# A change to a kernel

A Trainium2 kernel in raw Bass. Each change is traced through the code before it is run; then its result is given, and at the end why.

## The inputs

From the reference program:

~~~python
D_MODEL = 1024
BATCH = 1
SEQ = 512
DEPTH = 1
MIX_WIDTH = D_MODEL
MOBA_HEADS = 4
MOBA_WIDTH = MIX_WIDTH // 4
MOBA_DH = MOBA_WIDTH // MOBA_HEADS
MOBA_BLOCK = 256
MOBA_TOPK = 3
MOBA_Q_CHUNK = 16
MLSTM_HEADS = 4
MLSTM_WIDTH = MIX_WIDTH // 2
MLSTM_DV = MLSTM_WIDTH // MLSTM_HEADS
MLSTM_DQK = MLSTM_DV // 2
MLSTM_CHUNK = 64
MLSTM_CONV = 4
NSA_HEADS = 4
NSA_WIDTH = MIX_WIDTH - MOBA_WIDTH - MLSTM_WIDTH
NSA_DH = NSA_WIDTH // NSA_HEADS
NSA_CMP_LEN = 32
NSA_CMP_STRIDE = 16
NSA_CMP_HIDDEN = 256
NSA_SEL_BLOCK = 64
NSA_TOPN = 8
NSA_WINDOW = 512
NSA_Q_CHUNK = 64
D_FF = 4 * D_MODEL
NORM_EPS = 1e-6
NEG_INF = -1e30
IN_SPLITS = (
    MOBA_WIDTH, MOBA_WIDTH, MOBA_WIDTH,
    MLSTM_HEADS * MLSTM_DQK, MLSTM_HEADS * MLSTM_DQK,
    MLSTM_WIDTH, MLSTM_WIDTH,
    MLSTM_HEADS, MLSTM_HEADS,
    NSA_WIDTH,
    NSA_DH, NSA_DH, NSA_DH, NSA_DH, NSA_DH, NSA_DH,
    3 * NSA_HEADS,
)
D_IN = sum(IN_SPLITS)
kernel_name = 'hybrid_moba_mlstm_nsa_trunk'
def setup_inputs(seed: int = 0) -> dict:
    key = jax.random.key(seed)
    ks = jax.random.split(key, 14)
    f32 = jnp.float32
    def normal(k, shape, scale):
        return jax.random.normal(k, shape, f32) * scale
    qk_width = 2 * MLSTM_HEADS * MLSTM_DQK
    i_bias = normal(ks[5], (DEPTH, MLSTM_HEADS), 0.1)
    f_bias = jnp.linspace(3.0, 6.0, MLSTM_HEADS, dtype=f32)[None, :] + normal(ks[6], (DEPTH, MLSTM_HEADS), 0.1)
    return {
        'x': normal(ks[0], (BATCH, SEQ, D_MODEL), 1.0),
        'norm_g': 1.0 + normal(ks[1], (DEPTH, 4, D_MODEL), 0.02),
        'w_in': normal(ks[2], (DEPTH, D_MODEL, D_IN), D_MODEL ** -0.5),
        'mlstm_conv_w': normal(ks[3], (DEPTH, MLSTM_CONV, qk_width), MLSTM_CONV ** -0.5),
        'mlstm_conv_b': normal(ks[4], (DEPTH, qk_width), 0.02),
        'mlstm_gate_b': jnp.stack([i_bias, f_bias], axis=1),
        'nsa_cmp_pe': normal(ks[7], (DEPTH, 2, NSA_CMP_LEN, NSA_DH), 0.02),
        'nsa_cmp_w1': normal(ks[8], (DEPTH, 2, NSA_CMP_LEN * NSA_DH, NSA_CMP_HIDDEN), (NSA_CMP_LEN * NSA_DH) ** -0.5),
        'nsa_cmp_w2': normal(ks[9], (DEPTH, 2, NSA_CMP_HIDDEN, NSA_DH), NSA_CMP_HIDDEN ** -0.5),
        'head_g': 1.0 + normal(ks[10], (DEPTH, MIX_WIDTH), 0.02),
        'w_out': normal(ks[11], (DEPTH, MIX_WIDTH, D_MODEL), MIX_WIDTH ** -0.5),
        'w_mlp1': normal(ks[12], (DEPTH, D_MODEL, D_FF), D_MODEL ** -0.5),
        'w_mlp2': normal(ks[13], (DEPTH, D_FF, D_MODEL), D_FF ** -0.5),
    }
def setup_inputs(seed=0):
    import zlib
    import numpy as np
    out = dict(_drawn_inputs(seed))
    spreads = {}
    factors = {'mlstm_conv_b': 7.032, 'nsa_cmp_pe': 5.116, 'head_g': 3.844}
    for name, (base, spread) in spreads.items():
        noise = np.random.default_rng([zlib.crc32(name.encode()), seed]).standard_normal(out[name].shape)
        drawn = base * np.exp(spread * noise) if base else spread * noise
        out[name] = jnp.asarray(drawn.astype(out[name].dtype))
    for name, factor in factors.items():
        out[name] = (out[name] * factor).astype(out[name].dtype)
    return out
~~~

## The kernel

This version passes the check below. Parts that the changes do not touch are left out, as marked.

~~~python
from contextlib import ExitStack
import concourse.bass as bass
from concourse import mybir
ALU = mybir.AluOpType
ACT = mybir.ActivationFunctionType
AX = mybir.AxisListType
F32 = mybir.dt.float32
F32R = mybir.dt.float32r
BF16 = mybir.dt.bfloat16
I32 = mybir.dt.int32
P = 128
SEQ = 512
D = 1024
NT = SEQ // P
NC = D // P
DH = 64
DV = 128
# ... lines 18 to 21 left out
CMP_STRIDE, CMP_LEN, CMP_HID = 16, 32, 256
NCMP = (SEQ - CMP_LEN) // CMP_STRIDE + 1
NP_ = NCMP + 1
MQ, MK, MV, LQ, LK, LV, LO, LI, LF, NQ, KC, VC, KSL, VSL, KWN, VWN, NG, DIN = (
    0, 256, 512, 768, 1024, 1280, 1792, 2304, 2308, 2312, 2568, 2632, 2696, 2760, 2824, 2888, 2952, 2964)
BV, BS, BW, BG, BI, BF, BN = 0, 256, 320, 384, 396, 400, 404
CHUNK = 2048
RAW = 2
C_LV, C_B, C_LQ, C_LK, C_LO, C_KVS, C_NQ, C_MQ, C_MK, C_CMP, C_WO, C_MLP = 0, 2, 4, 5, 6, 8, 9, 10, 11, 12, 16, 20
FB = 4
NB = FF // P // FB
J_LV, J_B, J_CONV, J_LO, J_LI, J_LF, J_KV, J_KS, J_NQ, J_GC, J_MQ, J_MK, J_H = (
    0, 4, 8, 12, 16, 17, 18, 19, 20, 22, 23, 27, 31)
# ... lines 35 to 45 stand in the diff
CHUNK_ORDER = [*range(C_MQ), C_CMP + 2, C_CMP + 3, *range(C_MQ, C_CMP + 2), *range(C_WO, C_MLP)]
# ... lines 47 to 81 left out
SLOT = {s: n for n, s in enumerate(SLOTS)}
# ... lines 83 to 93 left out
def raw_slot(c):
# ... lines 95 to 101 stand in the diff
        cursor = [base]
        def at(name, shape, dt, offset):
            return nc.alloc_sbuf_tensor_at(name, shape, dt, offset=offset)
        def put(name, shape, dt):
            size = 2 if dt == BF16 else 4
            for d in shape[1:]:
                size *= d
            size = (size + 63) // 64 * 64
            cursor[0] += size
            return at(name, shape, dt, cursor[0] - size)
        raw = [put(f"raw{r}", [P, CHUNK], F32) for r in range(RAW)]
# ... lines 113 to 115 left out
        xT_h = put("xT_h", [P, NC, SEQ], F32R)
        xT_l = put("xT_l", [P, NC, SEQ], F32R)
# ... lines 118 to 123 left out
        xres = put("xres", [P, NT, D], F32)
        gain_a = put("gain_a", [P, D], F32)
        ident = put("ident", [P, P], F32)
        zero1 = put("zero1", [P, 1], F32)
        eps1 = put("eps1", [P, 1], F32)
        stat = put("stat", [P, 256], F32)
        o_dead = cursor[0]
        identb = put("identb", [P, P], BF16)
# ... lines 132 to 140 stand in the diff
        peT = put("peT", [P, CMP_LEN], F32)
        junkb = put("junkb", [P, DV], F32)
        wide = put("wide", [P, 48], F32)
# ... lines 144 to 149 left out
        gel = put("gel", [P, 2, 2 * NP_], F32)
        gelr = put("gelr", [P, 2, HEADS, NP_], F32)
        o_cg = cursor[0]
# ... lines 153 to 159 stand in the diff
        ring_l.append(at("ring_l3", [P, CHUNK], F32R, o_a + 8320))
        y = at("y", [P, NT, D], F32, o_a + 16512)
        o_m = o_a + 32896
        mqT = at("mqT", [P, 2, SEQ], F32, o_m)
        mkT = at("mkT", [P, 2, SEQ], F32, o_m + 4096)
        nqT = at("nqT", [P, 2, SEQ], F32, o_m + 8192)
# ... lines 166 to 168 left out
        kselT = at("kselT", [P, SEQ], F32, o_m + 12288)
        kwinT = at("kwinT", [P, SEQ], F32, o_m + 14336)
        zB = at("zB", [P, NT, BN], F32, o_m + 16384)
        hid = at("hid", [P, NT, HEADS, DV + 1], F32, o_m + 22848)
        mq_st = at("mq_st", [P, HEADS, SEQ], F32R, o_m + 22848)
        o_p = o_m + 31104
        probs = at("probs", [P, 3, SEQ], F32, o_p)
# ... lines 176 to 186 stand in the diff
        work = at("work", [P, SEQ], F32, o_p + 8192)
        ysq = at("ysq", [P, SEQ], F32, o_p + 10240)
        junk = at("junk", [P, D], F32, o_p + 8192)
# ... lines 190 to 213 left out
        ps = ctx.enter_context(nc.psum_tensor("ps", [P, 8, 512], F32))
        SS_X, SS_ML, SS_NSA, SS_MB, SS_O, SS_X1, SS_Y = 0, 4, 20, 36, 52, 56, 60
        R_X, R_ML, R_NSA, R_MB, R_O, R_X1, R_Y = 68, 72, 88, 104, 120, 124, 128
# ... lines 217 to 231 left out
        def sem(name):
# ... lines 233 to 244 stand in the diff
        nq_hi, nq_lo_ready, nk_hi, nk_lo_ready = (sem(n) for n in ("nq_hi", "nq_lo_ready", "nk_hi", "nk_lo_ready"))
# ... lines 246 to 249 left out
        stored = sem("stored")
# ... lines 251 to 262 stand in the diff
        conv_lin, conv_acc, conv_sig = sem("conv_lin"), sem("conv_acc"), sem("conv_sig")
        silu_done = sem("silu_done")
        blk_ready = sem("blk_ready")
        ks_ready, fold_ready = sem("ks_ready"), sem("fold_ready")
# ... lines 267 to 292 left out
        def reads(n):
            return (read_v if READER[n] == "v" else read_a), READER[:n + 1].count(READER[n])
# ... lines 295 to 307 left out
            return (up_done, s[1] + 1) if s[0] == "up" else (down_done, PER_STRASSEN * s[1] + 2 * (s[2] + 1))
# ... lines 309 to 314 stand in the diff
            if n == 0:
                return lo_first, len(SHARED) + 1
            return (sum_lo, SUMS.index(n) + 1) if by_sums(n) else (lo_done, SLOT0 + POOL_SLOTS.index(n) + 1)
# ... lines 318 to 336 left out
        def chunk_parts(c):
            def kn(lo, n, k0=0, kn_=NC):
                return w_in[0, k0 * P:(k0 + kn_) * P, lo:lo + n].rearrange("(k p) n -> p k n", p=P)
            if c in (C_B, C_B + 1):
                k0 = 4 * (c - C_B)
# ... lines 342 to 363 left out
        def grid(t, c):
            n = chunk_parts(c)[0]
            return t[:, 0:size(c)].rearrange("p (k n) -> p k n", n=n)
        block = ctx.enter_context(nc.Block())
        @block.sync
        def _(sp):
            def load_chunk(c):
                if c == C_CMP + 2:
                    sp.wait_ge(silu_done, 4)
                elif c == C_CMP + 3:
                    pass
                elif C_WO <= c < C_WO + RAW:
                    sp.wait_ge(cmp_used, c - C_WO + 1)
                elif c >= RAW:
                    sp.wait_ge(lo_done, split_no(c - RAW) + 1)
                    if c - RAW in SHARED and raw_slot(c) < RAW:
                        sp.wait_ge(lo_first, SHARED.index(c - RAW) + 1)
                    if c == 2:
                        sp.wait_ge(first_used, 1)
                    if c == 3:
                        sp.wait_ge(job_done, J_LV + 1)
                view = grid(raw[raw_slot(c)], c)
                parts = chunk_parts(c)[1]
                k0 = 0
                for j, ((n0, n), src) in enumerate(parts):
                    if C_CMP <= c < C_WO:
                        dst = view[DH * j:DH * j + DH, :, :]
                    elif C_WO <= c:
                        kk = src.shape[1]
                        dst = view[:, k0:k0 + kk, :]
                        k0 += kk
# ... lines 395 to 427 stand in the diff
                        p, m = divmod(h, 2)
# ... lines 429 to 439 left out
            def load_down(b):
# ... lines 441 to 446 left out
                src = w2[0, 512 * b:512 * b + 512, :].rearrange("(q f p) n -> p q f n", q=2, f=2)
# ... lines 448 to 612 left out
        def _(act):
            def high_half(c):
                act.wait_ge(raw_in[c % RAW], raw_full(c))
                if c == C_WO + 2:
                    act.wait_ge(ml_p, 2 * NT)
                if c == C_WO + 3:
                    act.wait_ge(ml_o, len(ML_UNITS))
                elif c >= 3:
                    act.wait_ge(*released(ring_previous(c)))
                n, r = size(c), ring_slot(c)
                nc.scalar.activation(ring_h[r][:, 0:n], raw[c % RAW][:, 0:n], ACT.Copy).then_inc(hi_done, 1)
# ... lines 624 to 628 left out
            def x_root(t):
                act.wait_ge(x_in[t], 16)
                nc.scalar.activation(junk[:], xres[:, t, :], ACT.Square,
                                     accum_out=stat[:, SS_X + t:SS_X + t + 1]).then_inc(x_sq, 1)
# ... lines 633 to 681 stand in the diff
                act.wait_ge(conv_acc, n + 1)
                nc.scalar.activation(sig[:, n % 2, :], qkT[:, n, :], ACT.Sigmoid).then_inc(conv_sig, 1)
# ... lines 684 to 690 left out
            act.wait_ge(*reads(J_B + NT - 1))
            nc.scalar.activation(gt[:], zB[:, :, BG:BG + 12], ACT.Sigmoid).then_inc(gates_ready, 1)
# ... lines 693 to 699 stand in the diff
            act.wait_ge(lf_step, 1)
# ... lines 701 to 732 stand in the diff
            act.wait_ge(gcol_ready, 1)
            for h in range(HEADS):
                if h == 2:
                    act.wait_ge(job_done, J_MK + 2)
# ... lines 737 to 743 stand in the diff
                for j in range(NT):
                    last = nc.scalar.activation(decay(h, slice(j, NT), j),
                                                ps[:, J_MB[h] % 8, j * P:SEQ].rearrange("p (i t) -> p i t", t=P),
                                                ACT.Exp, scale=-1.0, bias=gcol[:, j, h:h + 1])
                last.then_inc(read_a, 1)
                act.wait_ge(read_a, reads(J_MB[h])[1])
                nc.scalar.activation(zero1[:], zero1[:], ACT.Copy).then_inc(w_exp, 1)
# ... lines 751 to 768 left out
            def moba_high(n):
# ... lines 770 to 772 left out
                if kind == "k":
                    if h == 0:
                        act.wait_ge(cs_done, 1)
                        act.wait_ge(read_v, reads(J_MK + 1)[1])
                    if h == 2:
                        act.wait_ge(co_done, 2)
                    nc.scalar.activation(mk_st[p][r, m, :], mkT[r, p, :], ACT.Copy).then_inc(mk_hi, 1)
# ... lines 780 to 786 stand in the diff
                    ml_evict(u - 1)
                if u == 1:
                    act.wait_ge(gelu_arg, 1)
                    nc.scalar.activation(cg[:, 3], cg[:, 2], ACT.Exp, scale=-1.5957691216057308).then_inc(gelu_exp, 1)
                if u == 3:
                    act.wait_ge(kv_cmp, 1)
                    nc.scalar.activation(kcT[:], ps[:, 4, 0:NP_], ACT.Copy).then_inc(kc_ready, 1)
# ... lines 794 to 1012 left out
        def _(dve):
# ... lines 1014 to 1033 left out
            def rsqrt1(ss, r, root, n, squared, count, offset=-0.5 * EPS):
# ... lines 1035 to 1038 left out
                link(nc.vector.reciprocal(yv, stat[:, root:root + 1]))
# ... lines 1040 to 1113 stand in the diff
                        qkT[:, n, back:SEQ], ps[:, (J_CONV + n) % 8, 0:SEQ - back],
                        cols[:, 4 * (3 - back) + n:4 * (3 - back) + n + 1], qkT[:, n, back:SEQ], ALU.mult, ALU.add)
                    if back < 3:
                        link(ins)
                    else:
                        ins.then_inc(read_v, 1)
                dve.wait_ge(read_v, reads(J_CONV + n)[1])
# ... lines 1121 to 1129 left out
            dve.wait_ge(job_done, J_LI + 1)
            nc.vector.scalar_tensor_tensor(g_row[:, 1, :], ps[0:HEADS, J_LI % 8, :], gb[:, 0:1], g_row[:, 0, :],
                                           ALU.add, ALU.subtract).then_inc(read_v, 1)
# ... lines 1133 to 1138 stand in the diff
            dve.wait_ge(job_done, J_GC + 1)
            nc.vector.tensor_copy(m_split[:, 0, :], g_row[:, 2, :]).then_inc(m_ready, 1)
# ... lines 1141 to 1148 stand in the diff
            dve.wait_ge(job_done, J_H + 1)
            for j in range(2):
                last = nc.vector.tensor_copy(hsb[:, j, :], ps[:, CMP_BANK[j], 0:CMP_HID])
            last.then_inc(read_v, 1)
            dve.wait_ge(job_done, J_H + 2)
            nc.vector.tensor_copy(cg[:, 0], ps[:, HT_BANK, 0:4 * NP_].rearrange("p (t n) -> p t n", t=2)).then_inc(read_v, 1)
# ... lines 1155 to 1523 left out
            n0, n1, held = parts[1]
# ... lines 1525 to 1534 left out
        def _(pe):
            def mm3(o, sh, sl, mh, ml, start, stop):
                nc.tensor.matmul(o, sh, mh, start=start, stop=False)
                nc.tensor.matmul(o, sh, ml, start=False, stop=False)
                return nc.tensor.matmul(o, sl, mh, start=False, stop=stop)
            def bank_free(n):
                if n >= 8:
                    pe.wait_ge(*reads(n - 8))
            def chunk(c):
                pe.wait_ge(lo_done, split_no(c) + 1)
                if c in SHARED:
# ... lines 1546 to 1558 stand in the diff
                    nc.tensor.matmul(ps[:, 0, :], ident[:], four, start=True, stop=True)
            def first_group():
                pe.wait_ge(consts, 2)
# ... lines 1562 to 1618 stand in the diff
                    for t in range(NT):
                        if q == 0:
                            bank_free(j0 + t)
                        for k in range(4):
                            kk = 4 * q + k
                            last = mm3(ps[:, (j0 + t) % 8, 0:n], xT_h[:, kk, t * P:(t + 1) * P], xT_l[:, kk, t * P:(t + 1) * P],
                                       wh[:, k, :], wl[:, k, :], kk == 0, kk == NC - 1)
                        if q == 1:
                            last.then_inc(job_done, 1)
                        elif t == NT - 1:
                            last.then_inc(part_used, 1)
            def feature_group(j0, c):
# ... lines 1631 to 1638 stand in the diff
                    last.then_inc(job_done, 1)
            first_group()
# ... lines 1641 to 1650 stand in the diff
            pe.wait_ge(*reads(J_B + NT - 1))
            for job, b0 in ((J_LI, BI), (J_LF, BF)):
# ... lines 1653 to 1655 left out
                last.then_inc(job_done, 1)
# ... lines 1657 to 1665 left out
            def spread(h):
# ... lines 1667 to 1670 left out
                nc.tensor.matmul(ps[:, J_MB[h] % 8, :], sel[:, h, :], m_split[:, 1, :], start=False, stop=True).then_inc(job_done, 1)
# ... lines 1672 to 1676 left out
            spread(3)
# ... lines 1678 to 1683 stand in the diff
                pe.wait_ge(raw_in[raw_slot(c)], raw_full(c))
                w = grid(raw[raw_slot(c)], c)
# ... lines 1686 to 1942 left out
            def down_last():
                slots = [mlp_slot(SLOT["down", LAST, j]) for j in range(4)]
                pe.wait_ge(al_ready, 2 * LAST + FB)
                for t in range(NT):
# ... lines 1947 to 1949 left out
                    for n0, n1 in pieces:
# ... lines 1951 to 1956 left out
                        for f in range(FB):
                            wh, wl = slots[2 * e + f // 2]
# ... lines 1959 to 1969 left out
            for b in range(LAST):
# ... lines 1971 to 1974 left out
                if b < LAST - 1:
# ... lines 1976 to 1991 stand in the diff
    build(nc, *args, o)
    r = run_bass_kernel_spmd(nc, [arrays], core_ids=[0])
    return r.results[0]["out_0"]
~~~

## The check

Each version is built for the chip and then run in the instruction-level simulator with its race detector on. The run must end, and the outputs must be finite and agree with the reference within bounds. A version can fail by a data race, a semaphore race, a deadlock, NaN or inf, wrong values, a read of memory that it has not written, or a refusal by the build. The simulator fills memory that was never written with NaN and refuses most reads of bytes that still belong to an earlier tile.

## Change 1, to the kernel above

~~~diff
--- before.py
+++ after.py
@@ -35,11 +35,11 @@
 J_MB = (25, 26, 29, 30)
 NJOB = 33
 HT_BANK = 4
-PARAM_BANK = 3
-X_BANK = [4, 2, 6, 6]
+G_BANK = 3
+X_BANK = [6, 4, 6, 4]
 X_ORDER = [1, 2, 3, 0]
 ROW_BANK = 3
-READER = "vvvv" "vvvv" "vvvv" "aaaa" "v" "v" "a" "a" "aa" "a" "aa" "aa" "vv" "aa" "vv"
+READER = "vvvv" "vvvv" "vvvv" "aaaa" "v" "v" "v" "v" "vv" "a" "vv" "aa" "vv" "aa" "vv"
 K_ORDER = [2, 3, 4, 5, 6, 7, 0, 1]
 PAIRS = [("sel", 0), ("sel", 1), ("win", 0), ("win", 1), ("moba", 0), ("moba", 1)]
 SHARED = ()
@@ -95,7 +95,7 @@
     return {C_CMP + 2: 2, C_CMP + 3: 3}.get(c, c % RAW)
 def split_no(c):
     return c if c < C_CMP else c - (C_WO - C_CMP)
-def build(nc, x, norm_g, w_in, conv_w, conv_b, gate_b, cmp_pe, cmp_w1, cmp_w2, head_g, w_out, w1, w2, out):
+def build(nc, x, norm_g, w_in, gate_b, cmp_w1, cmp_w2, w_out, w1, w2, x_turned, col_params, pe_turned, out):
     ctx = ExitStack()
     with ctx:
         base = (nc.sbuf_base + 63) // 64 * 64
@@ -132,9 +132,7 @@
         mask_s = put("mask_s", [P, P], BF16)
         mask_c = put("mask_c", [P, NT, 2, NP_], BF16)
         vis = put("vis", [P, NT], F32)
-        rows = put("rows", [28, P], F32)
         cols = put("cols", [P, 28], F32)
-        pe_rows = put("pe_rows", [CMP_LEN, P], F32)
         gb = put("gb", [HEADS, 2], F32)
         w2k = put("w2k", [P, 2, 2, DH], F32)
         w2v = put("w2v", [P, 2, DH], F32)
@@ -153,7 +151,7 @@
         cg = put("cg", [P, 4, 2, 2 * NP_], F32)
         hsb = at("hsb", [P, 2, CMP_HID], F32, o_cg)
         sel = at("sel", [HEADS, HEADS, P], F32R, o_cg)
-        o_a = cursor[0]
+        cursor[0] = o_a = max(cursor[0], o_dead + 8192)
         lv1 = at("lv1", [P, NT, HEADS, DV + 1], F32, o_a)
         qkT = at("qkT", [P, 4, SEQ], F32, o_a + 8320)
         ring_h.append(at("ring_h3", [P, CHUNK], F32R, o_a))
@@ -176,11 +174,8 @@
         probsT = at("probsT", [P, 3, SEQ], F32, o_p + 6144)
         sig = at("sig", [P, 2, SEQ], F32, o_p)
         oT = at("oT", [P, SEQ], F32, o_p + 6144)
-        g_rows = at("g_rows", [NC, P], F32, o_p)
-        g_cols = at("g_cols", [P, NC], F32, o_p + 512)
-        ones_sq = at("ones_sq", [P, P], F32, o_p + 1024)
-        rstd_diag = at("rstd_diag", [P, 2, P], F32, o_p + 1536)
-        x_row = at("x_row", [P, P], F32, o_p + 2560)
+        x_land = at("x_land", [P, NC + NT * D], F32, o_a + 16512)
+        x_row = at("x_row", [P, SEQ], F32, o_a + 16512 + 3072)
         xf = at("xf", [P, NC, P], F32, o_m + 4096)
         blk = at("blk", [P, CMP_LEN, NP_], F32, o_p + 8192)
         raw += [at("raw2", [P, CHUNK], F32, o_p), at("raw3", [P, CHUNK], F32, o_m + 22848)]
@@ -233,12 +228,12 @@
             return ctx.enter_context(nc.semaphore(name))
         x_in = [sem(f"x_in{t}") for t in range(NT)]
         small_in = sem("small_in")
-        gain0_in, g_cols_t, g_cols_ready, ones_set = sem("gain0_in"), sem("g_cols_t"), sem("g_cols_ready"), sem("ones_set")
-        first_t, first_used, xf_ready = sem("first_t"), sem("first_used"), sem("xf_ready")
-        diag_ready, row_done, xn_ready, x_scaled = sem("diag_ready"), sem("row_done"), sem("xn_ready"), sem("x_scaled")
-        x1_half, row1_done, x_row_ready = sem("x1_half"), sem("row1_done"), sem("x_row_ready")
-        x1_gained, held_set = sem("x1_gained"), sem("held_set")
-        lv_half = [sem("lv_half0"), sem("lv_half1")]
+        params_in, gain_set, row_done, x_row_ready, conv_row = (
+            sem(n) for n in ("params_in", "gain_set", "row_done", "x_row_ready", "conv_row"))
+        first_half, first_used, xf_ready, xf_half = sem("first_half"), sem("first_used"), sem("xf_ready"), sem("xf_half")
+        x_land_in = [sem(f"x_land_in{t}") for t in range(NT)]
+        x_scaled, held_set = sem("x_scaled"), sem("held_set")
+        lv_k, lv_half = [sem("lv_k0"), sem("lv_k1")], sem("lv_half")
         hi_first, x_rstd = sem("hi_first"), sem("x_rstd")
         gain1_in, gain2_in, gain3_in = sem("gain1_in"), sem("gain2_in"), sem("gain3_in")
         raw_in = [sem(f"raw_in{r}") for r in range(RAW + 2)]
@@ -251,12 +246,9 @@
         consts = sem("consts")
         hi_done, lo_done = sem("hi_done"), sem("lo_done")
         part_used, cmp_used = sem("part_used"), sem("cmp_used")
-        x_sq, hn_ready, xt_done, xh_ready, xl_ready = (sem(n) for n in
-                                                      ("x_sq", "hn_ready", "xt_done", "xh_ready", "xl_ready"))
+        x_sq, xh_ready, xl_ready = sem("x_sq"), sem("xh_ready"), sem("xl_ready")
         lo_first = sem("lo_first")
         eps_set, root_done = sem("eps_set"), sem("root_done")
-        params_t = sem("params_t")
-        params_ready = sem("params_ready")
         job_done = sem("job_done")
         read_v, read_a = sem("read_v"), sem("read_a")
         chain = sem("chain")
@@ -309,6 +301,10 @@
         def slot(ring, n):
             return ring[[1, 2, 0, 3][n // 2 % 4]][:, 1024 * (n % 2):1024 * (n % 2) + 1024].rearrange(
                 "p (k n) -> p k n", k=8 if SLOTS[n][0] == "up" else 2)
+        gain_cols = x_land[:, 0:NC]
+        def x_tile(t, k0=0, k1=NC):
+            n0 = NC + D * t
+            return x_land[:, n0 + P * k0:n0 + P * k1].rearrange("p (c q) -> p c q", q=P)
         def squares_of(q):
             return ps[:, up_bank(2 * q):up_bank(2 * q) + 2, :].rearrange("p b (a t) -> p (b a) t", a=2)
         def slot_low(n):
@@ -395,33 +391,35 @@
                     else:
                         dst = view[:, :, n0:n0 + n]
                     sp.dma_start(dst, src).then_inc(raw_in[raw_slot(c)], 16)
-            def load_lv(q, half):
+            def load_lv(q, k0, k1, done):
                 view, src = grid(raw[q], C_LV + q), chunk_parts(C_LV + q)[1][0][1]
-                k = slice(2 * half, 2 * half + 2)
-                sp.dma_start(view[:, k, :], src[:, k, :]).then_inc(raw_in[q] if half else lv_half[q], 16)
+                sp.dma_start(view[:, k0:k1, :], src[:, k0:k1, :]).then_inc(done, 16)
+            def load_turned(n0, n1, done):
+                sp.dma_start(x_land[:, n0:n1], x_turned[:, n0:n1]).then_inc(done, 16)
             def load_x(t):
                 sp.dma_start(xres[:, t, :], x[0, t * P:(t + 1) * P, :]).then_inc(x_in[t], 16)
-            load_x(0)
-            load_lv(0, 0)
-            load_lv(0, 1)
-            load_x(1)
-            load_lv(1, 0)
-            load_lv(1, 1)
-            load_x(2)
-            load_x(3)
-            sp.dma_start(rows[0:16, :], conv_w[0].rearrange("k (c p) -> (k c) p", p=P)).then_inc(small_in, 16)
-            sp.dma_start(rows[16:20, :], conv_b[0].rearrange("(c p) -> c p", p=P)).then_inc(small_in, 16)
-            sp.dma_start(rows[20:28, :], head_g[0].rearrange("(c p) -> c p", p=P)).then_inc(small_in, 16)
-            sp.dma_start(pe_rows[:].rearrange("l (j d) -> l j d", j=2), cmp_pe[0].rearrange("j l d -> l j d")).then_inc(small_in, 16)
+            load_turned(0, NC + D // 2, first_half)
+            load_lv(0, 0, 1, lv_k[0])
+            load_lv(0, 1, 2, lv_k[1])
+            load_lv(0, 2, 4, raw_in[0])
+            load_turned(NC + D // 2, NC + D, x_land_in[0])
+            load_lv(1, 0, 2, lv_half)
+            load_turned(NC + D, NC + 2 * D, x_land_in[1])
+            load_lv(1, 2, 4, raw_in[1])
+            load_turned(NC + 2 * D, NC + 3 * D, x_land_in[2])
+            load_turned(NC + 3 * D, NC + 4 * D, x_land_in[3])
+            load_chunk(2)
+            for t in range(NT):
+                load_x(t)
+            sp.dma_start(cols[:], col_params).then_inc(params_in, 16)
+            sp.dma_start(peT[:], pe_turned).then_inc(params_in, 16)
             with nc.allow_non_contiguous_dma(reason="eight gate biases"):
-                sp.dma_start(gb[:], gate_b[0].rearrange("j h -> h j")).then_inc(small_in, 16)
-            load_chunk(2)
+                sp.dma_start(gb[:], gate_b[0].rearrange("j h -> h j")).then_inc(params_in, 16)
             for s in range(2):
                 sp.dma_start(w2k[:, :, s, :], cmp_w2[0, 0].rearrange("(t p) d -> p t d", p=P)).then_inc(small_in, 16)
             sp.dma_start(w2v[:], cmp_w2[0, 1].rearrange("(t p) d -> p t d", p=P)).then_inc(small_in, 16)
             for c in CHUNK_ORDER[3:]:
                 if c == C_WO:
-                    sp.wait_ge(hn_ready, NT - 2)
                     sp.dma_start(gain_a[:], norm_g[0, 1:2, :].to_broadcast([P, D])).then_inc(gain1_in, 16)
                 if c == C_WO + 2:
                     for h in range(HEADS):
@@ -633,49 +631,43 @@
                 act.wait_ge(x_sq, t + 1)
                 root(SS_X + t, ROOT + t)
             def lv_high(q, half):
-                act.wait_ge(raw_in[q] if half else lv_half[q], 16)
+                if half:
+                    act.wait_ge(raw_in[q], 16)
+                elif q:
+                    act.wait_ge(lv_half, 16)
+                else:
+                    act.wait_ge(lv_k[0], 16)
+                    act.wait_ge(lv_k[1], 16)
                 n = slice(1024 * half, 1024 * half + 1024)
                 nc.scalar.activation(ring_h[q][:, n], raw[q][:, n], ACT.Copy).then_inc(hi_done if half else hi_first, 1)
-            def x_scale(t):
-                act.wait_ge(x_rstd, t + 1)
-                nc.scalar.activation(y[:, t, :], xres[:, t, :], ACT.Copy, scale=stat[:, R_X + t:R_X + t + 1]).then_inc(hn_ready, 1)
-            def x_diag(t):
-                act.wait_ge(x_rstd, t + 1)
-                nc.scalar.activation(rstd_diag[:, t, :], ident[:], ACT.Copy, scale=stat[:, R_X + t:R_X + t + 1]).then_inc(diag_ready, 1)
             def x_high(t):
                 for b in range(2):
-                    if t:
-                        act.wait_ge(x_scaled, 2 * X_ORDER.index(t) + b + 1)
-                    else:
-                        act.wait_ge(xn_ready, b + 1)
+                    act.wait_ge(x_scaled, 2 * X_ORDER.index(t) + b + 1)
                     nc.scalar.activation(xT_h[:, 4 * b:4 * b + 4, t * P:(t + 1) * P],
                                          ps[:, X_BANK[t] + b, :].rearrange("p (c q) -> p c q", c=4),
                                          ACT.Copy).then_inc(xh_ready, 1)
-            act.dma_start(g_rows[:], norm_g[0, 0, :].rearrange("(c p) -> c p", p=P)).then_inc(gain0_in, 16)
-            x_root(0)
+            act.wait_ge(first_half, 16)
+            for k in range(4):
+                nc.scalar.activation(xf[:, k, :], x_tile(0)[:, k, :], ACT.Copy, scale=gain_cols[:, k:k + 1]).then_inc(xf_ready, 1)
+                if k == 0:
+                    nc.scalar.activation(ps[:, G_BANK, 0:NC], gain_cols, ACT.Copy).then_inc(gain_set, 1)
             lv_high(0, 0)
             lv_high(0, 1)
-            act.wait_ge(consts, 2)
-            x_diag(0)
-            x_root(1)
             lv_high(1, 0)
-            x_diag(1)
+            x_high(1)
             lv_high(1, 1)
-            x_high(1)
-            x_root(2)
-            x_scale(2)
-            x_root(3)
             x_high(2)
-            x_scale(3)
-            high_half(2)
             x_high(3)
             x_high(0)
+            high_half(2)
+            for t in range(NT):
+                x_root(t)
             for c in (3, 4, 5, 6):
                 high_half(c)
             def conv_linear(n):
-                act.wait_ge(job_done, J_CONV + n + 1)
+                act.wait_ge(conv_row, n + 1)
                 if n == 0:
-                    act.wait_ge(params_ready, 1)
+                    act.wait_ge(params_in, 48)
                 nc.scalar.activation(qkT[:, n, :], ps[:, (J_CONV + n) % 8, :], ACT.Identity,
                                      scale=cols[:, 12 + n:13 + n], bias=cols[:, 16 + n:17 + n]).then_inc(conv_lin, 1)
             def conv_sigmoid(n):
@@ -693,7 +685,9 @@
             high_half(8)
             for t in range(NT):
                 act.wait_ge(job_done, J_LO + t + 1)
-                nc.scalar.activation(y[:, t, 256:768], ps[:, (J_LO + t) % 8, :], ACT.Sigmoid).then_inc(read_a, 1)
+                act.wait_ge(x_rstd, t + 1)
+                nc.scalar.activation(y[:, t, 256:768], ps[:, (J_LO + t) % 8, :], ACT.Sigmoid,
+                                     scale=stat[:, R_X + t:R_X + t + 1]).then_inc(read_a, 1)
             high_half(9)
             act.wait_ge(job_done, J_LF + 1)
             nc.scalar.activation(g_row[:, 0, :], ps[0:HEADS, J_LF % 8, :], ACT.Abs, bias=gb[:, 1:2]).then_inc(lf_step, 1)
@@ -701,32 +695,17 @@
             nc.scalar.activation(g_row[:, 0, :], g_row[:, 0, :], ACT.Exp, scale=-1.0).then_inc(lf_step, 1)
             act.wait_ge(lf_step, 2)
             nc.scalar.activation(g_row[:, 0, :], g_row[:, 0, :], ACT.Ln, bias=1.0).then_inc(lf_ready, 1)
-            act.wait_ge(job_done, J_KV + 1)
-            act.wait_ge(params_ready, 2)
             nc.scalar.activation(blk[:, :, NCMP], peT[:], ACT.Copy).then_inc(blk_ready, 1)
-            for a in range(2):
-                src = ps[:, J_KV % 8, :].rearrange("p (n b) -> p b n", b=16)[:, :, a:a + NCMP]
-                last = nc.scalar.activation(blk[:, 16 * a:16 * a + 16, 0:NCMP], src, ACT.Copy)
-                last.then_inc(read_a if a else blk_ready, 1)
-            act.wait_ge(job_done, J_KS + 1)
-            nc.scalar.activation(kselT[0:DH, :], ps[0:DH, J_KS % 8, :], ACT.Copy).then_inc(ks_ready, 1)
-            nc.scalar.activation(kwinT[DH:P, :], ps[DH:P, J_KS % 8, :], ACT.Copy).then_inc(read_a, 1)
             act.wait_ge(ks_ready, 1)
             act.dma_start(kselT[DH:P, :], kselT[0:DH, :]).then_inc(dup_in, 16)
-            act.wait_ge(read_a, reads(J_KS)[1])
+            act.wait_ge(*reads(J_KS))
             act.dma_start(kwinT[0:DH, :], kwinT[DH:P, :]).then_inc(dup_in, 16)
             high_half(10)
-            for p in range(2):
-                act.wait_ge(job_done, J_NQ + p + 1)
-                nc.scalar.activation(nqT[:, p, :], ps[:, (J_NQ + p) % 8, :], ACT.Copy, scale=DH ** -0.5).then_inc(read_a, 1)
             act.wait_ge(job_done, J_GC + 1)
             nc.scalar.activation(gcol[:].rearrange("p t h -> p (t h)"), ps[:, J_GC % 8, 0:16], ACT.Copy).then_inc(gcol_ready, 1)
             nc.scalar.activation(emc[:].rearrange("p t h -> p (t h)"), ps[:, J_GC % 8, 16:32], ACT.Exp,
                                  scale=-1.0).then_inc(read_a, 1)
             high_half(11)
-            for p in range(2):
-                act.wait_ge(job_done, J_MQ + p + 1)
-                nc.scalar.activation(mqT[:, p, :], ps[:, (J_MQ + p) % 8, :], ACT.Copy, scale=DH ** -0.5).then_inc(read_a, 1)
             def nq_high(h):
                 r = half_rows(h % 2)
                 nc.scalar.activation(nq_st[r, h, :], nqT[r, h // 2, :], ACT.Copy).then_inc(nq_hi, 1)
@@ -737,7 +716,7 @@
                     act.wait_ge(dup_in, 32)
                     for k, keys_ in enumerate((kselT, kwinT)):
                         nc.scalar.activation(nk_st[:, k, :], keys_[:], ACT.Copy).then_inc(nk_hi, 1)
-                    act.wait_ge(read_a, reads(J_NQ + 1)[1])
+                    act.wait_ge(*reads(J_NQ + 1))
                     nq_high(0)
                     nq_high(1)
                 act.wait_ge(job_done, J_MB[h] + 1)
@@ -780,7 +759,7 @@
                 else:
                     act.wait_ge(ml_y, h + 1)
                     if h == 0:
-                        act.wait_ge(read_a, reads(J_MQ + 1)[1])
+                        act.wait_ge(*reads(J_MQ + 1))
                     nc.scalar.activation(mq_st[r, h, :], mqT[r, p, :], ACT.Copy).then_inc(mq_hi, 1)
             for u in range(len(ML_UNITS)):
                 if u >= 1:
@@ -1040,74 +1019,55 @@
                 link(nc.vector.tensor_scalar(a, v, yv, yv, ALU.mult, ALU.mult))
                 return nc.vector.tensor_scalar(yv, a, 1.5, yv, ALU.add, ALU.mult)
             nc.vector.memset(eps1[:], EPS).then_inc(eps_set, 1)
-            nc.vector.memset(ones_sq[:], 1.0).then_inc(ones_set, 1)
             link(nc.vector.memset(lv1[:, :, :, DV:DV + 1], 1.0))
-            def gain_cols(b):
-                return g_cols[:, 4 * b:4 * b + 4].rearrange("p (c o) -> p c o", o=1).to_broadcast([P, 4, P])
             def x_bank(t, b):
                 return ps[:, X_BANK[t] + b, :].rearrange("p (c q) -> p c q", c=4)
+            def held_gain(b):
+                return ps[:, G_BANK, 4 * b:4 * b + 4].rearrange("p (c o) -> p c o", o=1).to_broadcast([P, 4, P])
             def normalise(t):
                 rsqrt1(SS_X + t, R_X + t, ROOT + t, t + 1, x_sq, t + 1).then_inc(x_rstd, 1)
                 dve.wait_ge(x_rstd, t + 1)
             def x_gain(t):
-                dve.wait_ge(xt_done, t - 1)
+                dve.wait_ge(x_land_in[t], 16)
                 for b in range(2):
-                    nc.vector.tensor_tensor(x_bank(t, b), x_bank(t, b), gain_cols(b), ALU.mult).then_inc(x_scaled, 1)
+                    nc.vector.tensor_tensor(x_bank(t, b), x_tile(t, 4 * b, 4 * b + 4), held_gain(b), ALU.mult).then_inc(x_scaled, 1)
             def x_low(t):
                 for b in range(2):
                     dve.wait_ge(xh_ready, 2 * X_ORDER.index(t) + b + 1)
                     nc.vector.tensor_tensor(xT_l[:, 4 * b:4 * b + 4, t * P:(t + 1) * P], x_bank(t, b),
                                             xT_h[:, 4 * b:4 * b + 4, t * P:(t + 1) * P].bitcast(F32),
                                             ALU.subtract).then_inc(xl_ready, 1)
-            dve.wait_ge(g_cols_t, 1)
-            nc.vector.tensor_copy(g_cols[:], ps[:, 1, 0:NC]).then_inc(g_cols_ready, 1)
-            dve.wait_ge(g_cols_ready, 1)
-            for b in range(2):
-                dve.wait_ge(first_t, b + 1)
-                nc.vector.tensor_tensor(xf[:, 4 * b:4 * b + 4, :], x_bank(0, b), gain_cols(b), ALU.mult).then_inc(xf_ready, 1)
-            normalise(0)
-            normalise(1)
-            for b in range(2):
-                dve.wait_ge(x1_half, b + 1)
-                nc.vector.tensor_tensor(x_bank(1, b), x_bank(1, b), gain_cols(b), ALU.mult).then_inc(x1_gained, 1)
-            dve.wait_ge(row1_done, 1)
-            nc.vector.tensor_copy(x_row[:], ps[:, 1, 0:P]).then_inc(x_row_ready, 1)
-            dve.wait_ge(x_row_ready, 1)
-            for b in range(2):
-                dve.wait_ge(x1_gained, b + 1)
-                nc.vector.tensor_tensor(x_bank(1, b), x_bank(1, b),
-                                        x_row[:].rearrange("p (o q) -> p o q", o=1).to_broadcast([P, 4, P]), ALU.mult
-                                        ).then_inc(x_scaled, 1)
-            x_low(1)
-            normalise(2)
-            x_gain(2)
-            x_low(2)
-            normalise(3)
-            dve.wait_ge(row_done, 1)
-            row = ps[:, ROW_BANK, 0:P].rearrange("p (o q) -> p o q", o=1).to_broadcast([P, 4, P])
-            for b in range(2):
-                nc.vector.tensor_tensor(x_bank(0, b), xf[:, 4 * b:4 * b + 4, :], row, ALU.mult).then_inc(xn_ready, 1)
-            x_gain(3)
-            x_low(3)
-            x_low(0)
+            dve.wait_ge(gain_set, 1)
+            dve.wait_ge(x_land_in[0], 16)
+            nc.vector.tensor_tensor(xf[:, 4:8, :], x_tile(0, 4, 8), held_gain(1), ALU.mult).then_inc(xf_half, 1)
+            for t in X_ORDER:
+                if t == 0:
+                    dve.wait_ge(first_half, 16)
+                x_gain(t)
+                x_low(t)
+            for t in range(NT):
+                normalise(t)
+            def by_token(t):
+                return stat[:, R_X + t:R_X + t + 1]
             for t in range(NT):
                 dve.wait_ge(job_done, J_LV + t + 1)
                 held = ps[:, (J_LV + t) % 8, :].rearrange("p (h d) -> p h d", h=HEADS)
-                if t == 0:
-                    nc.vector.tensor_scalar(lv1[:, 0, :, 0:DV], held, stat[:, R_X:R_X + 1], None, ALU.mult).then_inc(read_v, 1)
-                else:
-                    nc.vector.tensor_copy(lv1[:, t, :, 0:DV], held).then_inc(read_v, 1)
+                nc.vector.tensor_scalar(lv1[:, t, :, 0:DV], held, by_token(t), None, ALU.mult).then_inc(read_v, 1)
             for t in range(NT):
                 dve.wait_ge(job_done, J_B + t + 1)
-                nc.vector.tensor_copy(zB[:, t, :], ps[:, (J_B + t) % 8, 0:BN]).then_inc(read_v, 1)
-            dve.wait_ge(params_t, 1)
-            nc.vector.tensor_copy(cols[:], ps[:, PARAM_BANK, 0:28]).then_inc(params_ready, 1)
-            nc.vector.tensor_copy(peT[:], ps[:, PARAM_BANK, 64:96]).then_inc(params_ready, 1)
+                nc.vector.tensor_scalar(zB[:, t, :], ps[:, (J_B + t) % 8, 0:BN], by_token(t), None, ALU.mult).then_inc(read_v, 1)
+            dve.wait_ge(row_done, 1)
+            nc.vector.tensor_copy(x_row[:], ps[:, G_BANK, :]).then_inc(x_row_ready, 1)
+            dve.wait_ge(x_row_ready, 1)
+            dve.wait_ge(params_in, 48)
             def silu(n):
                 dve.wait_ge(conv_sig, n + 1)
                 nc.vector.scalar_tensor_tensor(qkT[:, n, :], qkT[:, n, :], 1.0 if n < 2 else DH ** -0.5,
                                                sig[:, n % 2, :], ALU.mult, ALU.mult).then_inc(silu_done, 1)
             for n in range(4):
+                dve.wait_ge(job_done, J_CONV + n + 1)
+                held = ps[:, (J_CONV + n) % 8, :]
+                nc.vector.tensor_tensor(held, held, x_row[:], ALU.mult).then_inc(conv_row, 1)
                 dve.wait_ge(conv_lin, n + 1)
                 for back in (1, 2, 3):
                     ins = nc.vector.scalar_tensor_tensor(
@@ -1133,6 +1093,19 @@
             dve.wait_ge(read_v, reads(J_LI)[1])
             link(nc.vector.tensor_tensor_scan(g_row[:, 2, :], g_row[:, 1, :], g_row[:, 1, :], 0.0, ALU.max, ALU.max))
             nc.vector.tensor_tensor(g_row[:, 0, :], g_row[:, 0, :], g_row[:, 2, :], ALU.add).then_inc(read_v, 1)
+            dve.wait_ge(job_done, J_KV + 1)
+            for a in range(2):
+                each = (ps[:, J_KV % 8, :], x_row[:])
+                src, row = (r.rearrange("p (n b) -> p b n", b=16)[:, :, a:a + NCMP] for r in each)
+                last = nc.vector.tensor_tensor(blk[:, 16 * a:16 * a + 16, 0:NCMP], src, row, ALU.mult)
+                last.then_inc(read_v if a else blk_ready, 1)
+            dve.wait_ge(job_done, J_KS + 1)
+            nc.vector.tensor_tensor(kselT[0:DH, :], ps[0:DH, J_KS % 8, :], x_row[0:DH, :], ALU.mult).then_inc(ks_ready, 1)
+            nc.vector.tensor_tensor(kwinT[DH:P, :], ps[DH:P, J_KS % 8, :], x_row[DH:P, :], ALU.mult).then_inc(read_v, 1)
+            for p in range(2):
+                dve.wait_ge(job_done, J_NQ + p + 1)
+                nc.vector.scalar_tensor_tensor(nqT[:, p, :], ps[:, (J_NQ + p) % 8, :], DH ** -0.5, x_row[:],
+                                               ALU.mult, ALU.mult).then_inc(read_v, 1)
             dve.wait_ge(consts, 2)
             nc.vector.tensor_reduce(fold[:], ident[:].rearrange("p (g n) -> p n g", n=NP_), AX.X, ALU.add
                                     ).then_inc(fold_ready, 1)
@@ -1141,8 +1114,12 @@
             dve.wait_ge(m_ready, 1)
             nc.vector.tensor_tensor(m_split[:, 1, :], g_row[:, 2, :], m_split[:, 0, :].bitcast(F32), ALU.subtract).then_inc(m_ready, 1)
             for p in range(2):
+                dve.wait_ge(job_done, J_MQ + p + 1)
+                nc.vector.scalar_tensor_tensor(mqT[:, p, :], ps[:, (J_MQ + p) % 8, :], DH ** -0.5, x_row[:],
+                                               ALU.mult, ALU.mult).then_inc(read_v, 1)
+            for p in range(2):
                 dve.wait_ge(job_done, J_MK + p + 1)
-                nc.vector.tensor_copy(mkT[:, p, :], ps[:, (J_MK + p) % 8, :]).then_inc(read_v, 1)
+                nc.vector.tensor_tensor(mkT[:, p, :], ps[:, (J_MK + p) % 8, :], x_row[:], ALU.mult).then_inc(read_v, 1)
             for k, keys_ in enumerate((kselT, kwinT)):
                 dve.wait_ge(nk_hi, k + 1)
                 nc.vector.tensor_tensor(nk_lo[:, k, :], keys_[:], nk_st[:, k, :].bitcast(F32), ALU.subtract).then_inc(nk_lo_ready, 1)
@@ -1546,13 +1523,6 @@
                     pe.wait_ge(lo_first, SHARED.index(c) + 1)
                 r = ring_slot(c)
                 return grid(ring_h[r], c), grid(ring_l[r], c)
-            def x_transposes(t):
-                pe.wait_ge(hn_ready, t - 1)
-                if t == 3:
-                    pe.wait_ge(xl_ready, 2 * X_ORDER.index(2) + 2)
-                for c in range(NC):
-                    last = nc.tensor.transpose(ps[:, X_BANK[t] + c // 4, (c % 4) * P:(c % 4) * P + P], y[:, t, c * P:(c + 1) * P], ident[:])
-                last.then_inc(xt_done, 1)
             def warm(n):
                 four = ident[:].rearrange("p (o q) -> p o q", o=1).to_broadcast([P, 4, P])
                 for _ in range(n):
@@ -1562,57 +1532,35 @@
                 warm(1)
                 for _ in range(3):
                     nc.tensor.transpose(ps[:, 0, 0:P], ident[:], ident[:])
-                pe.wait_ge(gain0_in, 16)
-                nc.tensor.transpose(ps[:, 1, 0:NC], g_rows[:], ident[0:NC, 0:NC]).then_inc(g_cols_t, 1)
-                pe.wait_ge(x_in[0], 16)
-                for b in range(2):
-                    for c in range(4):
-                        k = 4 * b + c
-                        last = nc.tensor.transpose(ps[:, X_BANK[0] + b, c * P:c * P + P], xres[:, 0, k * P:(k + 1) * P], ident[:])
-                    last.then_inc(first_t, 1)
-                for q in range(2):
-                    pe.wait_ge(xf_ready, q + 1)
-                    w = grid(raw[q], C_LV + q)
+                for k in range(NC):
+                    q, kk = divmod(k, 4)
+                    if k < 4:
+                        pe.wait_ge(xf_ready, k + 1)
+                    elif k == 4:
+                        pe.wait_ge(xf_half, 1)
+                    if k < 2:
+                        pe.wait_ge(lv_k[k], 16)
+                    if k == 4:
+                        pe.wait_ge(lv_half, 16)
+                    if kk == 2:
+                        pe.wait_ge(raw_in[q], 16)
+                    last = nc.tensor.matmul(ps[:, J_LV % 8, :], xf[:, k, :], grid(raw[q], C_LV + q)[:, kk, :],
+                                            start=(k == 0), stop=(k == NC - 1))
+                    if kk == 3:
+                        last.then_inc(job_done if q else first_used, 1)
+                for t, q in ((1, 0), (2, 0), (1, 1), (2, 1), (3, 0), (3, 1)):
+                    if t == 3 and q == 0:
+                        pe.wait_ge(x_scaled, 2 * NT)
+                    pe.wait_ge(xl_ready, 2 * X_ORDER.index(t) + q + 1)
+                    wh, wl = chunk(C_LV + q)
                     for k in range(4):
-                        if k == 0:
-                            pe.wait_ge(lv_half[q], 16)
-                        if k == 2:
-                            pe.wait_ge(raw_in[q], 16)
-                        if k == 1 and q == 1:
-                            pe.wait_ge(ones_set, 1)
-                            pe.wait_ge(diag_ready, 2)
-                            nc.tensor.matmul(ps[:, 1, 0:P], ones_sq[:], rstd_diag[:, 1, :], start=True, stop=True).then_inc(row1_done, 1)
-                        last = nc.tensor.matmul(ps[:, J_LV % 8, :], xf[:, 4 * q + k, :], w[:, k, :], start=(q == 0 and k == 0),
-                                                stop=(q == 1 and k == 3))
-                    last.then_inc(job_done if q else first_used, 1)
-                    if q == 0:
-                        pe.wait_ge(x_in[1], 16)
-                        for b in range(2):
-                            for c in range(4):
-                                k = 4 * b + c
-                                last = nc.tensor.transpose(ps[:, X_BANK[1] + b, c * P:c * P + P], xres[:, 1, k * P:(k + 1) * P], ident[:])
-                            last.then_inc(x1_half, 1)
-                for t in range(1, NT):
-                    for q in range(2):
-                        pe.wait_ge(xl_ready, 2 * X_ORDER.index(t) + q + 1)
-                        wh, wl = chunk(C_LV + q)
-                        for k in range(4):
-                            if q == 1 and k == 1 and t == 1:
-                                x_transposes(2)
-                            kk = 4 * q + k
-                            last = mm3(ps[:, (J_LV + t) % 8, :], xT_h[:, kk, t * P:(t + 1) * P], xT_l[:, kk, t * P:(t + 1) * P],
-                                       wh[:, k, :], wl[:, k, :], kk == 0, kk == NC - 1)
-                        if q == 1:
-                            last.then_inc(job_done, 1)
-                        elif t == NT - 1:
-                            last.then_inc(part_used, 1)
-                        if q == 0 and t == 2:
-                            x_transposes(3)
-                        if q == 0 and t == 1:
-                            pe.wait_ge(ones_set, 1)
-                            pe.wait_ge(diag_ready, 1)
-                            pe.wait_ge(xl_ready, 2)
-                            nc.tensor.matmul(ps[:, ROW_BANK, 0:P], ones_sq[:], rstd_diag[:, 0, :], start=True, stop=True).then_inc(row_done, 1)
+                        kk = 4 * q + k
+                        last = mm3(ps[:, (J_LV + t) % 8, :], xT_h[:, kk, t * P:(t + 1) * P], xT_l[:, kk, t * P:(t + 1) * P],
+                                   wh[:, k, :], wl[:, k, :], kk == 0, kk == NC - 1)
+                    if q == 1:
+                        last.then_inc(job_done, 1)
+                    elif t == NT - 1:
+                        last.then_inc(part_used, 1)
             def token_group(j0, c0, n):
                 for q in range(2):
                     wh, wl = chunk(c0 + q)
@@ -1631,8 +1579,8 @@
                 wh, wl = chunk(c)
                 for j in range(2):
                     bank_free(j0 + j)
-                    if j0 + j == J_CONV + PARAM_BANK:
-                        pe.wait_ge(params_ready, 2)
+                    if j0 + j == J_CONV + G_BANK:
+                        pe.wait_ge(x_row_ready, 1)
                     for k in range(NC):
                         last = mm3(ps[:, (j0 + j) % 8, :], wh[:, k, j * P:(j + 1) * P], wl[:, k, j * P:(j + 1) * P],
                                    xT_h[:, k, :], xT_l[:, k, :], k == 0, k == NC - 1)
@@ -1641,10 +1589,12 @@
             pe.wait_ge(xl_ready, 2 * NT)
             token_group(J_B, C_B, BN)
             pe.wait_ge(consts, 13)
-            pe.wait_ge(small_in, 16 * 8)
-            pe.wait_ge(*reads(J_LV + PARAM_BANK))
-            nc.tensor.transpose(ps[:, PARAM_BANK, 0:28], rows[:], ident[0:28, 0:28])
-            nc.tensor.transpose(ps[:, PARAM_BANK, 64:96], pe_rows[:], ident[0:32, 0:32]).then_inc(params_t, 1)
+            pe.wait_ge(*reads(J_LV + G_BANK))
+            for t in range(NT):
+                pe.wait_ge(x_rstd, t + 1)
+                last = nc.tensor.transpose(ps[:, G_BANK, t * P:(t + 1) * P],
+                                           stat[:, R_X + t:R_X + t + 1].to_broadcast([P, P]), ident[:])
+            last.then_inc(row_done, 1)
             feature_group(J_CONV, C_LQ)
             feature_group(J_CONV + 2, C_LK)
             token_group(J_LO, C_LO, 512)
@@ -1678,6 +1628,7 @@
             pe.wait_ge(*reads(J_MQ))
             pe.wait_ge(*reads(J_MQ + 1))
             pe.wait_ge(blk_ready, 2)
+            pe.wait_ge(small_in, 16 * 3)
             pe.wait_ge(*reads(J_KV))
             for q in range(4):
                 c = C_CMP + q
@@ -1976,16 +1927,25 @@
                     for f in range(4 * b + 6, 4 * b + 10):
                         up(f)
             down_last()
-_INS = ["x", "norm_g", "w_in", "mlstm_conv_w", "mlstm_conv_b", "mlstm_gate_b", "nsa_cmp_pe", "nsa_cmp_w1",
-        "nsa_cmp_w2", "head_g", "w_out", "w_mlp1", "w_mlp2"]
+_INS = ["x", "norm_g", "w_in", "mlstm_gate_b", "nsa_cmp_w1", "nsa_cmp_w2", "w_out", "w_mlp1", "w_mlp2"]
+def turned(inputs):
+    import numpy as np
+    def by_columns(a):
+        return np.asarray(a).reshape(-1, P).T
+    tiles = np.asarray(inputs["x"]).reshape(NT, P, NC, P).transpose(3, 0, 2, 1).reshape(P, NT * D)
+    pe = np.asarray(inputs["nsa_cmp_pe"])[0].transpose(0, 2, 1).reshape(P, CMP_LEN)
+    return {"x_turned": np.concatenate([by_columns(inputs["norm_g"][0, 0]), tiles], axis=1),
+            "col_params": np.concatenate([by_columns(inputs[n]) for n in ("mlstm_conv_w", "mlstm_conv_b", "head_g")], axis=1),
+            "pe_turned": pe}
 def kernel(**inputs):
     import numpy as np
     import concourse.bacc as bacc
     from concourse.bass_utils import run_bass_kernel_spmd
     nc = bacc.Bacc("TRN2", target_bir_lowering=False, num_devices=1)
     arrays, args = {}, []
-    for name in _INS:
-        a = np.ascontiguousarray(inputs[name])
+    given = {name: inputs[name] for name in _INS} | turned(inputs)
+    for name, value in given.items():
+        a = np.ascontiguousarray(value)
         arrays[f"in_{name}"] = a
         args.append(nc.dram_tensor(f"in_{name}", a.shape, mybir.dt.from_np(a.dtype), kind="ExternalInput").ap())
     o = nc.dram_tensor("out_0", (1, SEQ, D), F32, kind="ExternalOutput").ap()
~~~

### Trace

1. Hunks in order.
- Constants: PARAM_BANK becomes G_BANK = 3, X_BANK becomes [6,4,6,4], and READER changes KV, KS, NQ and MQ from "a" to "v".
- Buffers: rows and pe_rows go, and o_a takes a floor. g_rows, g_cols, ones_sq and rstd_diag go, x_land is new, and x_row grows and moves.
- Semaphores are renamed, and gain_cols and x_tile are added.
- SP: turned x, split LV loads, later xres, direct cols/peT/gb. The hn_ready wait is removed.
- ACT: xf for k 0-3, gain copy to bank 3, roots after high_half(2), scaled LO sigmoid. KV/KS/NQ/MQ evictions leave.
- - DVE: gain multiply, then all normalise calls, with rstd applied at every eviction that the hunks change or add.
- PE: input transposes removed, interleaved LV tiles, rstd row into bank 3, small_in wait of 48.
- Host: turned() and a new argument list.

2. Space and overlap. x_land holds 8 + 4096 floats, 16416 bytes from o_a + 16512, so it ends at o_a + 32928. `o_m = o_a + 32896`, so it covers the first 32 bytes of mqT. mqT is first written for J_MQ, long after tile 3 was read. xf at o_m + 4096 is clear of x_land. x_row covers y-relative bytes 3072 to 5120. The sigmoid `y[:, t, 256:768]` covers 1024 to 3072 for t=0 and starts at 5120 for t=1, so it meets x_row exactly at its edges without touching it. Two 512-byte buffers leave. The floor on o_a serves an overlay in left-out lines, so no total can be formed.

3. Does writing x_row race a read of x_land? It covers floats 768 to 1280, in tiles 0 and 1. DVE alone reads those, and its write follows `dve.wait_ge(row_done, 1)`. PE reaches row_done after `xl_ready, 2 * NT` and after xf_half, so the reads completed. Sigmoid writes come behind job_done of J_LO, later still.

4. Host layout. The transpose (3,0,2,1) gives [feature, tile, chunk, token], matching x_tile's "(c q)". cols is 16 + 4 + 8 = 28 wide in the order of the former rows. pe, (2,32,64) to (2,64,32) to (128,32), equals the former transposed pe_rows. Nine names plus three turned arrays match build's twelve arrays before out.

5. First tile. Floats 0 to 520 signal first_half, and 520 to 1032 signal x_land_in[0]. ACT reads k 0-3 after first_half. DVE reads k 4-7 after x_land_in[0] and gain_set. PE k=0 waits xf_ready 1 and lv_k[0]; k=1 lv_k[1]; k=2 raw_in[0]; k=4 xf_half and lv_half; k=6 raw_in[1]. Each raw_in still gets 16 from chunks 0 and 1, so later thresholds hold. Chunk 2's load waits lo_done and first_used, so raw[0] is free.

6. Banks. Tile 1 uses 4,5; tile 2 uses 6,7; tile 3 uses 4,5; tile 0 uses 6,7. x_high(t) waits x_scaled 2·index+b+1, and x_low(t) waits the matching xh_ready. For tile 3, x_gain(3) follows x_low(1), which had both ACT reads done. For tile 0, x_gain(0) follows x_low(2). The read of a bank that x_gain wrote passes through ACT and back. Each tensor_tensor has one PSUM input, as the Trainium skill's PSUM page requires.

7. Can PE hit bank 3 while the gains are read? J_LV + 3 is bank 3, and `pe.wait_ge(x_scaled, 2 * NT)` before (3,0) covers all eight gain reads. Banks 1 and 2 hold the interleaved groups separately, so start flags do not clear each other. part_used comes at (3,0), the last use of chunk 0. J_B uses banks 4-7 after xl_ready 8.

8. rstd row. The transpose of a broadcast column gives out[i,j] = rstd[j], so x_row is by token. It waits reads(J_LV+3) and x_rstd 1 to 4. J_CONV + 3 = 11 is bank 3 and waits x_row_ready. x_row's own completion is awaited before use.

9. Cycle around the late roots? SP load_chunk(2) needs first_used and lo_done; ACT high_half(2) needs that chunk; roots need load_x, queued next. DVE normalise needs the roots, then evicts LV. PE fills J_B without any eviction, then waits. No edge leads back. junk and blk share o_p + 8192, but blk writes on ACT follow each `act.wait_ge(x_sq, t + 1)`, and DVE's follow too.

10. READER has 33 letters. DVE increments: LV 4, B 8, CONV 12, LI 13, LF 14, KV 15, KS 16, NQ 18, MQ 20, MK 22, H 24, in the order of the code. ACT: LO 4, GC 5, MB 9. Job order matches on both.

11. Is rstd applied to every projection? LV and zB by token (zB holds MV, values and gates), conv by conv_row, LO by the sigmoid scale, and KV, KS, NQ, MQ and MK by x_row. LI and LF take columns BI and BF, which are zB's, already scaled; their operand lines are left out. None is missed and none printed is doubled.

12. Conv loop. DVE multiplies in place and raises conv_row n+1. ACT conv_linear(n) waits it and raises conv_lin, which DVE awaits. This adds a DVE-to-ACT edge. If ACT alternates linear(n+1) with sigmoid(n) and DVE runs silu(n-1) in trip n, trip 1 gives conv_row 2, conv_lin 2, sigmoid 0 on conv_acc 1, silu 0, then trip 2 proceeds. Were all four linears ahead of the sigmoids with silu inside the trips, it would hang. The order is in left-out lines, so this stays open.

13. blk. ACT writes column 31 and DVE columns 0 to 30, disjoint. `blk_ready, 2` needs both increments, and reads(J_KV) covers a=1. peT, cols and gb are read on ACT after `params_in, 48`, the full total of three DMAs; DVE waits the same. small_in has three DMAs and PE waits 48 before the compress matmuls.

14. Keys and queries. The kselT copy DMA waits ks_ready; kwinT waits reads(J_KS), read_v 16. nqT is read after read_v 18, mqT after 20. DVE's KV, KS and NQ waits stand before m_split, whose J_GC job is later anyway, and GC's inputs end at read_v 14, already given. The removed consts wait on ACT is replaced for later work by job_done, behind PE's `consts, 2`.

15. The removed hn_ready wait preceded the gain_a load; gain_a has its own bytes and no earlier printed reader. Later writes into y over x_row depend on mk and compress results that follow the last x_row read, as far as the printed lines show.

16. Weighing: no printed line yields a fault. The riskiest new access is the reuse of bank 3 for gains, tile 3, the rstd row and conv, closed by `x_scaled, 2 * NT`, reads(J_LV+3) and x_row_ready. The leading residual risk is a hang in the left-out conv ordering, then a race in unseen users of moved buffers. The forecast is that the version passes.

Verdict before the run: it passes the check (chance of passing: 82 in 100).

### Result

The version passed the check. It also gave the right result on a Trainium2 chip.

## Why change 1 passed

A near version failed with a semaphore race:

~~~text
SemaphoreRace: DVE (I-1717) increments semaphore 112:xf_ready from 4 to 5 and is not ordered after PE (I-3192)'s wait for it >= 2, which can be met by Activation (I-639) (incremented it to 2) and also by this update: on hardware the wait may pass after either.
~~~

From that version to this one:

~~~diff
--- before.py
+++ after.py
@@ -231,5 +231,5 @@
         params_in, gain_set, row_done, x_row_ready, conv_row = (
             sem(n) for n in ("params_in", "gain_set", "row_done", "x_row_ready", "conv_row"))
-        first_half, first_used, xf_ready = sem("first_half"), sem("first_used"), sem("xf_ready")
+        first_half, first_used, xf_ready, xf_half = sem("first_half"), sem("first_used"), sem("xf_ready"), sem("xf_half")
         x_land_in = [sem(f"x_land_in{t}") for t in range(NT)]
         x_scaled, held_set = sem("x_scaled"), sem("held_set")
@@ -1040,5 +1040,5 @@
             dve.wait_ge(gain_set, 1)
             dve.wait_ge(x_land_in[0], 16)
-            nc.vector.tensor_tensor(xf[:, 4:8, :], x_tile(0, 4, 8), held_gain(1), ALU.mult).then_inc(xf_ready, 1)
+            nc.vector.tensor_tensor(xf[:, 4:8, :], x_tile(0, 4, 8), held_gain(1), ALU.mult).then_inc(xf_half, 1)
             for t in X_ORDER:
                 if t == 0:
@@ -1535,5 +1535,8 @@
                 for k in range(NC):
                     q, kk = divmod(k, 4)
-                    pe.wait_ge(xf_ready, min(k, 4) + 1)
+                    if k < 4:
+                        pe.wait_ge(xf_ready, k + 1)
+                    elif k == 4:
+                        pe.wait_ge(xf_half, 1)
                     if k < 2:
                         pe.wait_ge(lv_k[k], 16)
~~~

The easiest place to break is the split production of `xf`. ACT writes `xf[:, k, :]` for k 0 to 3, raising `xf_ready` once each; DVE writes `xf[:, 4:8, :]`. DVE waits only for `gain_set` and `x_land_in[0]`. ACT raises `gain_set` right after k = 0, so nothing orders DVE's product behind ACT's k = 1, 2 or 3.

The near version let DVE raise `xf_ready` too, and PE waited `min(k, 4) + 1`. The message names that pair: DVE (I-1717) and PE (I-3192)'s wait for >= 2, which ACT (I-639) or DVE can meet. If DVE's increment comes second, PE may read `xf[:, 1, :]` before ACT has written it. That early pass is not run.

Here DVE raises `xf_half`. The counts 1 to 4 of `xf_ready` come from ACT alone, in its order, and PE takes `pe.wait_ge(xf_half, 1)` at k = 4. The message shows the deciding rule broken: an increment from a second engine must be ordered after any wait it could also meet, or after the increments which that wait counts.

Bank 3 is guarded separately, by `pe.wait_ge(x_scaled, 2 * NT)`, the wait on `reads(J_LV + G_BANK)` and `x_row_ready`.

The trace in hindsight. Step 5 decided it, but only in part: it lists `xf_ready` 1 and `xf_half` without asking which engines raise each, the risk the near version shows. Step 16 ranked bank 3 first instead.

Step 7 is false: "covers all eight gain reads". `held_gain` is read nine times, eight in `x_gain` and once for `xf[:, 4:8, :]`. The ninth stands earlier in DVE's queue and is also covered by `xf_half`, so the conclusion holds.

The result settles for this program step 12's possible hang, which rested on left-out conv order, the space total left open in step 2, and the unseen users of moved buffers in steps 15 and 16. Step 11 rested on left-out gate operands; the right values settle it.

To carry over. When a change splits one buffer's producer between two engines, list who raises each semaphore and check that no later engine's increment can meet a low-count wait meant for the first. Give the second producer its own semaphore unless its increment is ordered after those waits or after the increments which they count.
